# Routing of the third token block moved beside the first V phase, decode row work moved earlier, and cache score units redistributed over the phases

A Trainium2 kernel in raw Bass, reviewed for correctness before it was run.

## The reference

~~~python
import math
import jax, jax.numpy as jnp
from jax import lax
import numpy as np
D_MODEL = 1024
BATCH = 1
SEQ = 512
DEPTH = 1
DEC_BATCH = 8
DEC_SEQ = 1
PAST_LEN = 4096
PAGE_SIZE = 128
MLA_HEADS = 8
MLA_NOPE = 64
MLA_ROPE = 32
MLA_V = 64
KV_RANK = 128
ROPE_THETA = 10000.0
FOX_HEADS = 8
FOX_DIM = 64
D_MIX = MLA_HEADS * MLA_V + FOX_HEADS * FOX_DIM
Q_BLOCK = 128
SPLITS = (MLA_HEADS * MLA_NOPE, MLA_HEADS * MLA_ROPE, KV_RANK, MLA_ROPE,
          FOX_HEADS * FOX_DIM, FOX_HEADS * FOX_DIM, FOX_HEADS * FOX_DIM, FOX_HEADS)
D_IN_PROJ = MLA_HEADS * (MLA_NOPE + MLA_ROPE) + KV_RANK + MLA_ROPE + 3 * FOX_HEADS * FOX_DIM + FOX_HEADS
PEER_HEADS = 8
PEER_KEYS = 128
PEER_EXPERTS = PEER_KEYS * PEER_KEYS
PEER_DKEY = 256
PEER_TOPK = 16
PEER_BLOCK = 128
NORM_EPS = 1e-6
NEG_INF = -1e30
kernel_name = 'hybrid_mla_fox_peer_step'
def rmsnorm(x, g):
    x32 = x.astype(jnp.float32)
    y = x32 * lax.rsqrt(jnp.mean(x32 * x32, axis=-1, keepdims=True) + NORM_EPS)
    return (y * g.astype(jnp.float32)).astype(x.dtype)
def rope(x, pos):
    half = MLA_ROPE // 2
    inv = jnp.power(ROPE_THETA, -jnp.arange(half, dtype=jnp.float32) / half)
    ang = pos.astype(jnp.float32)[:, None] * inv
    if x.ndim == 4:
        ang = ang[:, None, :]
    cos, sin = jnp.cos(ang), jnp.sin(ang)
    x32 = x.astype(jnp.float32)
    x1, x2 = x32[..., :half], x32[..., half:]
    return jnp.concatenate([x1 * cos - x2 * sin, x1 * sin + x2 * cos], axis=-1).astype(x.dtype)
def causal_block_attention(q_parts, k_parts, v, q_pos, k_pos, scale, c_q=None, c_k=None):
    B, T, H, _ = q_parts[0].shape
    qb = min(Q_BLOCK, T)
    nb = T // qb
    def blocks(a):
        return jnp.swapaxes(a.reshape((B, nb, qb) + a.shape[2:]), 0, 1)
    xs = (tuple(blocks(q) for q in q_parts), q_pos.reshape(nb, qb))
    if c_q is not None:
        xs = xs + (blocks(c_q),)
        ck = jnp.transpose(c_k, (0, 2, 1))[:, :, None, :]
    def one_block(args):
        qs, pos = args[0], args[1]
        s = None
        for qi, ki in zip(qs, k_parts):
            spec = 'bqhd,bsd->bhqs' if ki.ndim == 3 else 'bqhd,bshd->bhqs'
            term = jnp.einsum(spec, qi, ki, preferred_element_type=jnp.float32)
            s = term if s is None else s + term
        s = s * scale
        if c_q is not None:
            s = s + jnp.transpose(args[2].astype(jnp.float32), (0, 2, 1))[..., None] - ck
        mask = k_pos[None, :] <= pos[:, None]
        s = jnp.where(mask[None, None], s, NEG_INF)
        p = jax.nn.softmax(s, axis=-1)
        return jnp.einsum('bhqs,bshd->bqhd', p.astype(v.dtype), v)
    out = lax.map(one_block, xs)
    return jnp.swapaxes(out, 0, 1).reshape(B, T, H, v.shape[-1])
def token_mixers(xn, past, w_in, b_forget, g_q_nope, g_q_pe, g_ckv, g_k_pe, w_ukv, g_k_nope,
                 g_fox_q, g_fox_k, g_out_mla, g_out_fox, w_o):
    B, T, _ = xn.shape
    n_past = 0 if past is None else past[0].shape[1]
    pos = n_past + jnp.arange(T, dtype=jnp.int32)
    proj = jnp.einsum('btd,de->bte', xn, w_in)
    split_points = np.cumsum(SPLITS)[:-1].tolist()
    q_nope, q_pe, ckv, kpe, fq, fk, fv, f_logit = jnp.split(proj, split_points, axis=-1)
    q_nope = rmsnorm(q_nope.reshape(B, T, MLA_HEADS, MLA_NOPE), g_q_nope)
    q_pe = rope(rmsnorm(q_pe.reshape(B, T, MLA_HEADS, MLA_ROPE), g_q_pe), pos)
    ckv = rmsnorm(ckv, g_ckv)
    kpe = rope(rmsnorm(kpe, g_k_pe), pos)
    fq = rmsnorm(fq.reshape(B, T, FOX_HEADS, FOX_DIM), g_fox_q)
    fk = rmsnorm(fk.reshape(B, T, FOX_HEADS, FOX_DIM), g_fox_k)
    fv = fv.reshape(B, T, FOX_HEADS, FOX_DIM)
    logf = jax.nn.log_sigmoid((f_logit + b_forget).astype(jnp.float32))
    if past is None:
        ckv_all, kpe_all, fk_all, fv_all, logf_all = ckv, kpe, fk, fv, logf
    else:
        p_ckv, p_kpe, p_fk, p_fv, p_logf = past
        ckv_all = jnp.concatenate([p_ckv, ckv], axis=1)
        kpe_all = jnp.concatenate([p_kpe, kpe], axis=1)
        fk_all = jnp.concatenate([p_fk, fk], axis=1)
        fv_all = jnp.concatenate([p_fv, fv], axis=1)
        logf_all = jnp.concatenate([p_logf.astype(jnp.float32), logf], axis=1)
    S = n_past + T
    k_pos = jnp.arange(S, dtype=jnp.int32)
    kv = jnp.einsum('bsr,re->bse', ckv_all, w_ukv).reshape(B, S, MLA_HEADS, MLA_NOPE + MLA_V)
    k_nope = rmsnorm(kv[..., :MLA_NOPE], g_k_nope)
    v_mla = kv[..., MLA_NOPE:]
    o_mla = causal_block_attention((q_nope, q_pe), (k_nope, kpe_all), v_mla, pos, k_pos,
                                   (MLA_NOPE + MLA_ROPE) ** -0.5)
    c = jnp.cumsum(logf_all.astype(jnp.float32), axis=1)
    o_fox = causal_block_attention((fq,), (fk_all,), fv_all, pos, k_pos, FOX_DIM ** -0.5,
                                   c_q=c[:, n_past:], c_k=c)
    mixed = jnp.concatenate([rmsnorm(o_mla.reshape(B, T, MLA_HEADS * MLA_V), g_out_mla),
                             rmsnorm(o_fox.reshape(B, T, FOX_HEADS * FOX_DIM), g_out_fox)], axis=-1)
    out = jnp.einsum('bte,ed->btd', mixed, w_o)
    return out, (ckv, kpe, fk, fv, logf)
def peer_ffn(xn, w_peer_q, peer_sub_keys, peer_u, peer_v):
    B, T, D = xn.shape
    N = B * T
    n_blocks = -(-N // PEER_BLOCK)
    pad = n_blocks * PEER_BLOCK - N
    xf = jnp.pad(xn.reshape(N, D), ((0, pad), (0, 0))).reshape(n_blocks, PEER_BLOCK, D)
    def one_block(xb):
        q = jnp.einsum('td,de->te', xb, w_peer_q).reshape(PEER_BLOCK, PEER_HEADS, 2, PEER_DKEY // 2)
        s = jnp.einsum('thpc,hpkc->thpk', q, peer_sub_keys, preferred_element_type=jnp.float32)
        top_s, top_i = lax.top_k(s, PEER_TOPK)
        cand_s = (top_s[:, :, 0, :, None] + top_s[:, :, 1, None, :]).reshape(PEER_BLOCK, PEER_HEADS, PEER_TOPK * PEER_TOPK)
        cand_i = (top_i[:, :, 0, :, None] * PEER_KEYS + top_i[:, :, 1, None, :]).reshape(PEER_BLOCK, PEER_HEADS, PEER_TOPK * PEER_TOPK)
        best_s, best_pos = lax.top_k(cand_s, PEER_TOPK)
        expert = jnp.take_along_axis(cand_i, best_pos, axis=-1)
        gate = jax.nn.softmax(best_s, axis=-1)
        u = peer_u[expert]
        act = jax.nn.gelu(jnp.einsum('thkd,td->thk', u, xb, preferred_element_type=jnp.float32), approximate=False)
        return jnp.einsum('thk,thkd->td', (gate * act).astype(peer_v.dtype), peer_v[expert])
    y = lax.map(one_block, xf).reshape(n_blocks * PEER_BLOCK, D)[:N]
    return y.reshape(B, T, D).astype(xn.dtype)
def decoder_layer(x, past, g_attn, w_in, b_forget, g_q_nope, g_q_pe, g_ckv, g_k_pe, w_ukv, g_k_nope,
                  g_fox_q, g_fox_k, g_out_mla, g_out_fox, w_o, g_ffn, w_peer_q, peer_sub_keys, peer_u, peer_v):
    mix, rows = token_mixers(rmsnorm(x, g_attn), past, w_in, b_forget, g_q_nope, g_q_pe, g_ckv, g_k_pe,
                             w_ukv, g_k_nope, g_fox_q, g_fox_k, g_out_mla, g_out_fox, w_o)
    h = x + mix
    y = h + peer_ffn(rmsnorm(h, g_ffn), w_peer_q, peer_sub_keys, peer_u, peer_v)
    return y, rows
def setup_inputs(seed: int = 0) -> dict:
    key = jax.random.key(seed)
    k = jax.random.split(key, 32)
    f32 = jnp.float32
    def nrm(i, shape, scale):
        return scale * jax.random.normal(k[i], shape, f32)
    def gain(i, shape):
        return 1.0 + 0.1 * jax.random.normal(k[i], shape, f32)
    n_pages = PAST_LEN // PAGE_SIZE
    n_used = DEC_BATCH * n_pages
    n_pool = n_used + n_used // 4
    page_table = jax.random.permutation(k[7], n_pool)[:n_used].reshape(DEC_BATCH, n_pages).astype(jnp.int32)
    pool = (DEPTH, n_pool, PAGE_SIZE)
    return {
        'x_prompt': nrm(0, (BATCH, SEQ, D_MODEL), 1.0),
        'x_sample': nrm(1, (DEC_BATCH, DEC_SEQ, D_MODEL), 1.0),
        'cache_mla_latent': nrm(2, pool + (KV_RANK,), 1.0),
        'cache_mla_kpe': nrm(3, pool + (MLA_ROPE,), 1.0),
        'cache_fox_k': nrm(4, pool + (FOX_HEADS, FOX_DIM), 1.0),
        'cache_fox_v': nrm(5, pool + (FOX_HEADS, FOX_DIM), 1.0),
        'cache_fox_logf': jax.nn.log_sigmoid(3.0 + jax.random.normal(k[6], pool + (FOX_HEADS,), f32)),
        'page_table': page_table,
        'g_attn': gain(8, (DEPTH, D_MODEL)),
        'w_in': nrm(9, (DEPTH, D_MODEL, D_IN_PROJ), D_MODEL ** -0.5),
        'b_forget': jnp.linspace(1.0, 6.0, FOX_HEADS, dtype=f32)[None, :] + nrm(10, (DEPTH, FOX_HEADS), 0.1),
        'g_q_nope': gain(11, (DEPTH, MLA_NOPE)),
        'g_q_pe': gain(12, (DEPTH, MLA_ROPE)),
        'g_ckv': gain(13, (DEPTH, KV_RANK)),
        'g_k_pe': gain(14, (DEPTH, MLA_ROPE)),
        'w_ukv': nrm(15, (DEPTH, KV_RANK, MLA_HEADS * (MLA_NOPE + MLA_V)), KV_RANK ** -0.5),
        'g_k_nope': gain(16, (DEPTH, MLA_NOPE)),
        'g_fox_q': gain(17, (DEPTH, FOX_DIM)),
        'g_fox_k': gain(18, (DEPTH, FOX_DIM)),
        'g_out_mla': gain(19, (DEPTH, MLA_HEADS * MLA_V)),
        'g_out_fox': gain(20, (DEPTH, FOX_HEADS * FOX_DIM)),
        'w_o': nrm(21, (DEPTH, D_MIX, D_MODEL), D_MIX ** -0.5),
        'g_ffn': gain(22, (DEPTH, D_MODEL)),
        'w_peer_q': nrm(23, (DEPTH, D_MODEL, PEER_HEADS * PEER_DKEY), D_MODEL ** -0.5),
        'peer_sub_keys': nrm(24, (DEPTH, PEER_HEADS, 2, PEER_KEYS, PEER_DKEY // 2), (PEER_DKEY // 2) ** -0.5),
        'peer_u': nrm(25, (DEPTH, PEER_EXPERTS, D_MODEL), D_MODEL ** -0.5),
        'peer_v': nrm(26, (DEPTH, PEER_EXPERTS, D_MODEL), PEER_HEADS ** -0.5),
    }
def reference(x_prompt, x_sample, cache_mla_latent, cache_mla_kpe, cache_fox_k, cache_fox_v, cache_fox_logf,
              page_table, g_attn, w_in, b_forget, g_q_nope, g_q_pe, g_ckv, g_k_pe, w_ukv, g_k_nope,
              g_fox_q, g_fox_k, g_out_mla, g_out_fox, w_o, g_ffn, w_peer_q, peer_sub_keys, peer_u, peer_v):
    def gather(cache):
        g = cache[page_table]
        return g.reshape((g.shape[0], g.shape[1] * g.shape[2]) + g.shape[3:])
    y_prompt, y_sample = x_prompt, x_sample
    prompt_rows, sample_rows = [], []
    for l in range(DEPTH):
        lw = (g_attn[l], w_in[l], b_forget[l], g_q_nope[l], g_q_pe[l], g_ckv[l], g_k_pe[l], w_ukv[l],
              g_k_nope[l], g_fox_q[l], g_fox_k[l], g_out_mla[l], g_out_fox[l], w_o[l], g_ffn[l],
              w_peer_q[l], peer_sub_keys[l], peer_u[l], peer_v[l])
        y_prompt, rows_p = decoder_layer(y_prompt, None, *lw)
        past = (gather(cache_mla_latent[l]), gather(cache_mla_kpe[l]), gather(cache_fox_k[l]),
                gather(cache_fox_v[l]), gather(cache_fox_logf[l]))
        y_sample, rows_s = decoder_layer(y_sample, past, *lw)
        prompt_rows.append(rows_p)
        sample_rows.append(rows_s)
    lat_p, kpe_p, fk_p, fv_p, lf_p = [jnp.stack([r[i] for r in prompt_rows]) for i in range(5)]
    lat_s, kpe_s, fk_s, fv_s, lf_s = [jnp.stack([r[i] for r in sample_rows]) for i in range(5)]
    return (y_prompt, y_sample, lat_p, kpe_p, fk_p, fv_p, lf_p, lat_s, kpe_s, fk_s, fv_s, lf_s)
_drawn_inputs = setup_inputs
def setup_inputs(seed=0):
    import zlib
    import numpy as np
    out = dict(_drawn_inputs(seed))
    spreads = {}
    factors = {}
    for name, (base, spread) in spreads.items():
        noise = np.random.default_rng([zlib.crc32(name.encode()), seed]).standard_normal(out[name].shape)
        drawn = base * np.exp(spread * noise) if base else spread * noise
        out[name] = __import__('jax').numpy.asarray(drawn.astype(out[name].dtype))
    for name, factor in factors.items():
        out[name] = (out[name] * factor).astype(out[name].dtype)
    return out
~~~

## The kernel before

This version passed the check below.

Parts that the change does not touch are left out, as marked.

~~~python
from contextlib import ExitStack
import numpy as np
import concourse.bass as bass
from concourse import mybir
ALU = mybir.AluOpType
ACT = mybir.ActivationFunctionType
AX = mybir.AxisListType
F32 = mybir.dt.float32
U32 = mybir.dt.uint32
I32 = mybir.dt.int32
P = 128
D = 1024
DC = D // P
T = 512
NB = T // P
BD = 8
PAST = 4096
PAGE = 128
NPG = PAST // PAGE
H = 8
NOPE = 64
RP = 32
VD = 64
R = 128
FD = 64
KM = NOPE + RP
KF = FD + 2
QW = H * (KM + KF)
WIN = 2472
PHEADS = 8
NHP = 2 * PHEADS
TOPK = 16
SLOTS = PHEADS * TOPK
EPS = 1e-6
S_MLA = float(KM) ** -0.5
S_FOX = float(FD) ** -0.5
NEG = -1e30
RING = 8
KU = 4
NU = 2 * NPG
NCH = 8
CW = PAST // NCH
K_U1, K_V1, K_U2, K_V2 = range(0, 17), range(17, 32), range(32, 60), range(60, 64)
S_U, S_V = 106, 119
V_V2, V_U3 = range(0, 17), range(17, NPG)
HPG = [4, 2, 1, 1]
NG = [16 // m for m in HPG]
GB = [sum(NG[:b]) for b in range(NB)]
NGROUPS = sum(NG)
TAIL_QPE, TAIL_CKV, TAIL_KPE, TAIL_F = 0, 256, 384, 416
TAIL = 424
G_QN, G_QPE, G_CKV, G_KPE, G_KN, G_FQ, G_FK, G_BF = 0, 64, 96, 224, 256, 320, 384, 448
GS = 456
C_ID, C_MASK, C_TRI, C_ONES, C_COS, C_SIN, C_DIM, C_IOTA, C_END = 0, 128, 256, 384, 512, 592, 672, 706, 722
E_HM, E_BT, E_B, E_VE, E_PAR, E_MOD, E_END = 0, 256, 384, 392, 1416, 1418, 1420
def build(nc, x_prompt, x_sample, w_in, w_k, w_v, w_kT, w_o, w_q, sub_keys, gains, g_cols, g_ffn, consts, dec_consts,
          pages, page_rows, kt_pool, kpe_pool, vn_pool, logf_pool, peer_u, peer_v,
          y_prompt, y_sample, lat_p, kpe_p, fk_p, fv_p, lf_p, lat_s, kpe_s, fk_s, fv_s, lf_s):
    ctx = ExitStack()
    with ctx:
        def sb(name, shape, dt=F32):
            return ctx.enter_context(nc.sbuf_tensor(name, shape, dt))
        def sem(name):
            return ctx.enter_context(nc.semaphore(name))
        h_dram = nc.dram_tensor("h_scratch", (NB * P + BD, D), F32, kind="Internal").ap()
        qs_dram = nc.dram_tensor("q_scratch", (BD, QW), F32, kind="Internal").ap()
        ks_dram = nc.dram_tensor("k_scratch", (BD, QW), F32, kind="Internal").ap()
        vs_dram = nc.dram_tensor("v_scratch", (BD, H * FD), F32, kind="Internal").ap()
        cs_dram = nc.dram_tensor("c_scratch", (BD, R), F32, kind="Internal").ap()
        KB = 256
        arena = sb("arena", [P, 184 * KB])
        def part(kib, n):
            a = int(kib * KB)
            return arena[:, a:a + n]
        KT = part(0, 16 * T).rearrange("p (h t) -> p h t", h=16)
        V = part(32, NB * D).rearrange("p (b n) -> p b n", b=NB)
        QT = [part(48 + 8 * b, 16 * P).rearrange("p (h t) -> p h t", h=16) for b in range(NB)]
# ... lines 78 to 104 left out
        SA = part(0, PAST)
        CB = part(16, 2 * 3 * CW).rearrange("p (i k n) -> p i k n", i=2, k=3)
# ... lines 107 to 118 left out
        KS = part(0, QW)[0:BD, :]
        QK = part(5.25, 16 * KM)[0:BD, :]
        QN = part(11.5, 1024)[0:BD, :]
        QS = part(16, QW)[0:BD, :]
# ... lines 123 to 125 left out
        WO_S = [16, 20, 24, 32, 36, 40, 44, 48]
        wo_s = [part(k, D) for k in WO_S]
        WQ_S = [160, 168, 176, 0, 8, 52, 60, 144]
# ... lines 129 to 143 left out
        LG = part(168, PAST)
# ... lines 145 to 148 left out
        QKB = [7, 5, 6, 7, 5, 6, 7, 5]
        KVB = [5, 5, 5, 5, 2]
        OPB = [5, 6, 6, 6]
        XB = [5, 2, 2, 2]
        RB = [[4, 5, 6, 4], [4, 5, 2, 3], [4, 5, 2, 3], [4, 5, 2, 3]]
# ... lines 154 to 187 left out
        ps = ctx.enter_context(nc.psum_tensor("ps", [P, 8, 512], F32))
# ... lines 189 to 193 left out
        PT = [x.rearrange("p (i n) -> p i n", i=2) for x in [hb[:, :]] + [part(172, 1024)] * 3]
# ... lines 195 to 256 left out
        xn2_done = sem("xn2_done")
        q_ps = sem("q_ps")
        q_done = sem("q_done")
        qr_done = sem("qr_done")
# ... lines 261 to 273 left out
        w_done = sem("w_done")
        w_ps = sem("w_ps")
        W_done = sem("W_done")
        y_done = sem("y_done")
        dm_done = sem("dm_done")
        s_mT = sem("s_mT")
        s_h = sem("s_h")
        s_gT = sem("s_gT")
        ssk_in = sem("ssk_in")
        gates_done = sem("gates_done")
        oL_done = sem("oL_done")
        oLT_ps = sem("oLT_ps")
        v_step = sem("v_step")
        a_step = sem("a_step")
        dec_in = sem("dec_in")
        k_in = [sem(f"k_in{i}") for i in range(KU)]
        k_used = sem("k_used")
        n_ps = sem("n_ps")
        sqd_done = sem("sqd_done")
        sqd_used = sem("sqd_used")
        abr_done = sem("abr_done")
        dq_done = sem("dq_done")
        d_ps = sem("d_ps")
        chunk_r0 = sem("chunk_r0")
        chunk_done = sem("chunk_done")
        lg_gathered = sem("lg_gathered")
        dq_in = sem("dq_in")
        s_sum = sem("s_sum")
        s_op = sem("s_op")
        s_xn = sem("s_xn")
        s_tr = sem("s_tr")
# ... lines 305 to 329 left out
        ROWS = [P] * NB + [BD]
        SBLK = NB
        PROJ_ORDER = [3, 2, 4, 0, 1]
        ORDER = [SBLK] + list(range(NB))
        def k_landed(n):
            r = n // KU + 1
            return 128 * r if n < NU else 128 * (NU // KU) + 64 * (r - NU // KU)
        def gcol(i):
            return 32 * (i % 4) + i // 4
        LAST_ROWS = []
        for k in range(P):
# ... lines 341 to 345 left out
        def row_of(kind, k):
            return 2 * P * (NB - 1) + P + LAST_ROWS.index((kind, k))
        def v_row(b, k):
            return 2 * P * b + P + k if b < NB - 1 else row_of("token", k)
        @block.sync
        def _(sp):
# ... lines 352 to 365 left out
            def store_rows(t):
# ... lines 367 to 375 left out
                sp.dma_start(outs[1], rp9[0:n, 8, :]).then_inc(rows_out, 16)
                kf = Kk[0:n, H * KM:].rearrange("p (h d) -> p h d", h=H)
                sp.dma_start(outs[2].rearrange("t (h d) -> t h d", h=H), kf[:, :, 0:FD]).then_inc(rows_out, 16)
                sp.dma_start(outs[3], fv).then_inc(rows_out, 16)
                sp.dma_start(outs[4], lf[0:n, b, :]).then_inc(rows_out, 16)
                if b == SBLK:
                    sp.dma_start(qs_dram, Qk[0:n, :]).then_inc(s_rows, 16)
                    sp.dma_start(ks_dram, Kk[0:n, :]).then_inc(s_rows, 16)
                    sp.dma_start(vs_dram, Vs[0:n, :]).then_inc(s_rows, 16)
                    sp.dma_start(cs_dram, ckvn[0:n, :]).then_inc(s_rows, 16)
# ... lines 386 to 407 left out
            sp.dma_start(h_dram[0:P, :], h_of[0]).then_inc(h_stored[0], 16)
            sp.wait_ge(q_ps, 1)
            load_wq_quarter(2)
            sp.wait_ge(q_ps, 2)
            load_wq_quarter(3)
            store_rows(4)
# ... lines 414 to 418 left out
            sp.dma_start(hb[:, :], x_prompt[3 * P:4 * P, :]).then_inc(x_in, 16)
            for b in (1, 2):
                sp.wait_ge(h_made, b + 1)
                sp.dma_start(h_dram[b * P:(b + 1) * P, :], h_of[b]).then_inc(h_stored[b], 16)
            sp.wait_ge(o_ps, NGROUPS)
            for c in (0, 1, 2, 3, 4, 5, 7):
                sp.dma_start(wq[:, c, :], w_q[:, c, :]).then_inc(wq_in, 16)
            sp.wait_ge(xn2_done, 3)
            sp.wait_ge(h_stored[1], 16)
            sp.wait_ge(h_stored[2], 16)
            sp.dma_start(wq[:, 6, :], w_q[:, 6, :]).then_inc(wq_in, 16)
            sp.wait_ge(op_ps, NB)
            sp.dma_start(skT, sub_keys).then_inc(sk_late_in, 16)
            sp.wait_ge(h_made, NB)
            sp.dma_start(h_dram[3 * P:4 * P, :], h_of[3]).then_inc(h_stored[3], 16)
            sp.wait_ge(sc_done, 4 * NB)
            sp.dma_start(dcon, dec_consts).then_inc(dec_in, 16)
            sp.dma_start(wkd, w_k).then_inc(dec_in, 16)
            sp.dma_start(wkTd, w_kT).then_inc(dec_in, 16)
            sp.dma_start(QS, qs_dram).then_inc(dec_in, 16)
            sp.dma_start(KS, ks_dram).then_inc(dec_in, 16)
            sp.dma_start(prow, page_rows).then_inc(dec_in, 16)
            sp.wait_ge(const2_in, 16 * 4)
            def load_unit(n):
                i, par, slot = n // 2 % NPG, n % 2, n % KU
                if n >= KU:
                    sp.wait_ge(k_used, n - KU + 1)
                for j in range(4):
                    e = i * 8 + par * 4 + j
                    pg = sp.value_load(ptab[0:1, e:e + 1], min_val=0, max_val=kt_pool.shape[0] - 1)
                    src = kt_pool if n < NU else vn_pool
                    sp.dma_start(kbuf[:, slot, j, :], src[bass.ds(pg, 1), :, :]
                                 .rearrange("a p n -> p (a n)")).then_inc(k_in[slot], 16)
                    if n < NU:
                        sp.dma_start(kpb[32 * j:32 * j + RP, slot, :], kpe_pool[bass.ds(pg, 1), :, :]
                                     .rearrange("a p n -> p (a n)")).then_inc(k_in[slot], 16)
# ... lines 455 to 483 left out
        def _(pool):
            def gather(table, index, q):
                pool.indirect_dma_start(ring[:, q % RING, :], None, table,
                                        bass.IndirectOffsetOnAxis(ap=index, axis=0)).then_inc(g[q % RING], 16)
            pool.wait_ge(q_ps, 4)
            def gather_logf(i):
                if i == 0:
# ... lines 491 to 496 left out
            for b in range(NB):
                if b:
                    pool.wait_ge(top_done, b + 1)
                for k in range(SLOTS):
                    if b == 0 and k % 32 == 0:
                        if k < 96:
                            pool.wait_ge(top_part, k // 32 + 1)
# ... lines 504 to 548 left out
        def _(act):
            steps = [0, 0, 0]
            LN_EXP = "natural_log_exp_and_others"
            act.preload_act_table_set(LN_EXP)
            def step(ins):
                steps[0] += 1
                ins.then_inc(a_step, 1)
                act.wait_ge(a_step, steps[0])
            def rms(n, hi, lo=0):
                steps[1] += 1
                act.wait_ge(rms_in, steps[1])
                step(nc.scalar.activation(lnv[0:n, lo:hi], ssv[0:n, lo:hi], ACT.Ln))
                nc.scalar.activation(r0v[0:n, lo:hi], lnv[0:n, lo:hi], ACT.Exp, scale=-0.5).then_inc(rms_out, 1)
            def x_squares(t):
                m = ROWS[ORDER[t]]
# ... lines 564 to 679 left out
            def copy_rows(b, i):
                act.wait_ge(q_ps, 4 * b + i + 1)
                nc.scalar.activation(qrows[:, 512 * i:512 * i + 512], ps[:, RB[b][i], :], ACT.Copy).then_inc(qr_done, 1)
            def copy_queries(b, i):
                if b == 0:
                    act.wait_ge(q_ps, i + 1)
                else:
                    act.wait_ge(qt_ps, 4 * (b - 1) + i + 1)
# ... lines 688 to 731 left out
            rms(P, 1)
            def route_copies(b):
                if b > 1:
                    copy_xT(b)
# ... lines 736 to 762 left out
            def close_tile(s):
                c, t = s // 4, s % 4
                act.wait_ge(sqd_used, 8 * (s + 1))
                if c >= 2 and t == 0:
                    act.wait_ge(chunk_done, c - 1)
                nc.scalar.activation(CB[:, c % 2, :, t * P:(t + 1) * P],
                                     ps[:, 4 + s % 2, 0:3 * P].rearrange("p (k n) -> p k n", k=3),
                                     ACT.Copy).then_inc(abr_done, 1)
                if t == 3:
                    act.wait_ge(abr_done, s + 1)
                    step(nc.scalar.activation(r0d[:, c % 2, :], CB[:, c % 2, 2, :], ACT.Ln, bias=dsm[:, 43:44],
                                              scale=1.0 / NOPE))
                    nc.scalar.activation(r0d[:, c % 2, :], r0d[:, c % 2, :], ACT.Exp,
                                         scale=-0.5).then_inc(chunk_r0, 1)
            def score_units(units):
                for n in units:
                    for q in range(4):
# ... lines 780 to 782 left out
                            act.wait_ge(sqd_used, m - 3)
                        nc.scalar.activation(squares[m % 4], ps[:, 2 + m % 2, :], ACT.Square).then_inc(sqd_done, 1)
                        if q == 1 and n % 2 == 0 and n != units[0]:
                            close_tile(n // 2 - 1)
                if units[-1] % 2:
                    close_tile(units[-1] // 2)
            def copy_probabilities(tiles):
                for s in tiles:
                    act.wait_ge(pd_ps, s + 2)
                    if s >= 2:
                        act.wait_ge(k_used, NU + 2 * s - 2)
                    nc.scalar.activation(pTd[:, s % 2, :], ps[:, 2 + s % 2, 0:P], ACT.Copy).then_inc(pd_done, 1)
            route_copies(1)
            gelu(0)
            load_h(0)
            gate_exp(1)
            route_copies(2)
            store_y(0)
            route_copies(3)
            act.wait_ge(dq_done, 1)
            act.wait_ge(d_ps, 1)
            nc.scalar.activation(qTd, ps[:, 6, 0:64].rearrange("p (c b) -> p c b", c=8), ACT.Copy)
            nc.scalar.activation(qpT8, ps[:, 6, 64:128].rearrange("p (c b) -> p c b", c=8), ACT.Copy).then_inc(d_sb, 1)
            score_units(K_U1)
            gelu(1)
            load_h(1)
            score_units(K_V1)
            gate_exp(2)
            score_units(K_U2[:4])
            store_y(1)
            score_units(K_U2[4:])
            gelu(2)
            load_h(2)
            score_units(K_V2)
            gate_exp(3)
            act.wait_ge(soft_max, 1)
# ... lines 819 to 853 left out
        def _(dve):
            count = {"step": 0, "rms": 0, "ssq": 0, "sq": 0}
            V_ = nc.vector
            def after(ins):
                count["step"] += 1
                ins.then_inc(v_step, 1)
                return count["step"]
            def step(ins):
                dve.wait_ge(v_step, after(ins))
            def rms(n, hi, lo=0):
                count["rms"] += 1
                dve.wait_ge(rms_out, count["rms"])
# ... lines 866 to 878 left out
            def bc(ap, n, h, d):
                return ap.unsqueeze(2).to_broadcast([n, h, d])
            def gb(a, n, h, d):
                return gs[0:n, a:a + d].unsqueeze(1).to_broadcast([n, h, d])
            dve.wait_ge(const_in, 16 * 3)
# ... lines 884 to 945 left out
            def queries_and_keys(t):
# ... lines 947 to 953 left out
                step(V_.tensor_reduce(ssv[0:n, 16:24], heads(s[0:n, 1024:1536], n), AX.X, ALU.add))
                V_.tensor_scalar(ssv[0:n, 0:24], ssv[0:n, 0:24], 1.0 / NOPE, EPS, ALU.mult, ALU.add).then_inc(rms_in, 1)
                rms(n, 24)
                V_.tensor_scalar(rv[0:n, 0:8], rv[0:n, 0:8], S_MLA, None, ALU.mult)
# ... lines 958 to 969 left out
                if b == SBLK:
                    V_.memset(q3f[0:n, :, FD + 1:FD + 2], 0.0)
                    V_.memset(k3f[0:n, :, FD:FD + 1], 0.0).then_inc(qk_done, 1)
                    return
                dve.wait_ge(c_ps, b + 1)
                cc = ps[:, 7, 256:256 + H].unsqueeze(2)
                V_.tensor_copy(q3f[:, :, FD + 1:FD + 2], cc)
                V_.tensor_scalar(k3f[:, :, FD:FD + 1], cc, -1.0, None, ALU.mult).then_inc(qk_done, 1)
            def copy_heads(b):
                for gi in range(1, 8, 2):
# ... lines 980 to 1066 left out
            def top16_of_two(two):
# ... lines 1068 to 1074 left out
                for i, (v, pos, src, rest) in enumerate(two):
                    dve.wait_ge(v_step, c[i])
                    c[i] = after(V_.max(v[:, 8:16], rest))
                for i, (v, pos, src, rest) in enumerate(two):
                    dve.wait_ge(v_step, c[i])
                    c[i] = after(V_.max_index(pos[:, 8:16], v[:, 8:16], rest))
                dve.wait_ge(v_step, c[1])
            def top_subkeys(b, scores, lo, hi):
                n = ROWS[b]
                for hp in range(lo, hi, 2):
                    top16_of_two([(topv[0:n, hp + i, :], topi[0:n, hp + i, :], scores(hp + i),
                                   mrep[0:n, i * P:(i + 1) * P]) for i in range(2)])
            def top_experts(b, lo=0, heads=PHEADS, done=top_done, between=None):
                n = ROWS[b]
                hp, m = slice(2 * lo, 2 * (lo + heads)), TOPK * heads
                own = slice(TOPK * lo, TOPK * lo + m)
                big = sc[0:n, b % 3, hp, :].rearrange("p g k -> p (g k)")
                b4 = big.rearrange("p (h a c) -> p h a c", h=heads, a=TOPK)
# ... lines 1093 to 1095 left out
                at = topi[0:n, hp].rearrange("p a b -> p (a b)")
                pos, hi = at[:, 0:m], at[:, m:2 * m]
                fpos = mrep[0:n, :].rearrange("p (i x) -> p i x", i=2)[:, :, 0:m]
                best = gate[0:n, b % 2, own]
# ... lines 1100 to 1110 left out
                if between:
                    between()
                step(V_.tensor_scalar(hi, pos, 4, None, ALU.logical_shift_right))
                V_.tensor_copy(fpos[:, 0, :], hi)
                step(V_.tensor_scalar(pos, pos, 15, None, ALU.bitwise_and))
                step(V_.tensor_copy(fpos[:, 1, :], pos))
                for i, dst in enumerate((eidf[0:n, own], fpos[:, 0, :])):
                    step(V_.tensor_tensor(b3, fpos[:, i, :].unsqueeze(2).to_broadcast([n, m, TOPK]), iota,
                                          ALU.is_equal))
# ... lines 1120 to 1123 left out
            def open_gates(b):
                n = ROWS[b]
                g3 = gate[0:n, b % 2, :].rearrange("p (h k) -> p h k", h=PHEADS)
                step(V_.tensor_copy(fz[0:n, 0, :].unsqueeze(2), g3[:, :, 0:1]))
                V_.tensor_tensor(g3, g3, bc(fz[0:n, 0, :], n, PHEADS, TOPK), ALU.subtract).then_inc(gexp_in, 1)
            def finish_gates(b):
                n = ROWS[b]
                g3 = gate[0:n, b % 2, :].rearrange("p (h k) -> p h k", h=PHEADS)
                dve.wait_ge(gexp_out, b + 1)
                step(V_.tensor_reduce(fz[0:n, 1, :], g3, AX.X, ALU.add))
                step(V_.reciprocal(fz[0:n, 2, :], fz[0:n, 1, :]))
                V_.tensor_tensor(g3, g3, bc(fz[0:n, 2, :], n, PHEADS, TOPK), ALU.mult).then_inc(gates_done, 1)
            def scores_of(b):
                return lambda hp: sc[:, b % 3, hp, :]
            def copy_idxT(b):
                n = ROWS[b]
                dve.wait_ge(idx_ps, b + 1)
                V_.tensor_copy((idxT if b < NB else idxS)[:, 0:n], ps[:, 7, 0:n]).then_inc(idxT_done, 1)
            def decode_queries_1():
                dve.wait_ge(dec_in, 96)
                m3 = heads(QK[:, 0:H * KM], BD)
                f3 = heads(QK[:, H * KM:H * KM + 512], BD)
                qm, km = heads(QS[:, 0:H * KM], BD), heads(KS[:, 0:H * KM], BD)
                qf, kf = heads(QS[:, H * KM:QW], BD), heads(KS[:, H * KM:QW], BD)
                V_.tensor_tensor(m3, qm, km, ALU.mult)
                step(V_.tensor_tensor(f3, qf[:, :, 0:FD], kf[:, :, 0:FD], ALU.mult))
                V_.tensor_reduce(dsm[0:BD, 8:16], m3, AX.X, ALU.add)
                V_.tensor_reduce(dsm[0:BD, 0:8], f3, AX.X, ALU.add)
                V_.tensor_copy(dsm[0:BD, 16:24], lf[0:BD, SBLK, :])
                V_.memset(dsm[0:BD, 24:32], 0.0)
                V_.memset(dsm[:, 43:44], EPS)
                V_.tensor_copy(heads(QN[:, 0:512], BD), qf[:, :, 0:FD])
                V_.tensor_tensor(heads(QN[:, 512:1024], BD), qm[:, :, 0:NOPE], gb(G_KN, BD, H, NOPE), ALU.mult)
                V_.memset(qz, 0.0)
                V_.memset(qpz, 0.0)
                V_.memset(qbd, 0.0).then_inc(dq_done, 1)
                dve.wait_ge(dq_done, 1)
                for i in range(2):
                    m = dsm[0:BD, 64 + 128 * i:192 + 128 * i].rearrange("p (b r) -> p b r", b=BD)
                    last = V_.tensor_tensor(m, dcon[0:BD, E_BT:E_BT + P].rearrange("p (b r) -> p b r", b=BD),
                                            dsm[0:BD, 16 * i:16 * i + 16].unsqueeze(1).to_broadcast([BD, BD, 16]),
                                            ALU.mult)
                last.then_inc(dq_in, 1)
            def decode_queries_2():
                dve.wait_ge(d_sb, 1)
                for half in range(2):
                    hs_ = slice(64 * half, 64 * half + 64)
                    last = V_.tensor_copy(qbd[hs_, :, 8 * half:8 * half + 8], qTd[hs_, 4:8, :])
# ... lines 1172 to 1191 left out
                last.then_inc(dq_done, 1)
            def u_dots(b, lo, hi, between):
                for k in range(lo, hi):
                    for f in between.get(k, []):
                        f()
# ... lines 1197 to 1200 left out
                    V_.tensor_tensor_reduce(rows, rows, x, 1.0, 0.0, ALU.mult, ALU.add,
                                            acc[:, k:k + 1]).then_inc(u_used, 1)
            def u_phase(b, between, first=0, last=None):
                u_dots(b, first, SLOTS, between)
                if last:
                    last()
# ... lines 1207 to 1212 left out
                V_.tensor_copy(Wd, ps[:, 7, 0:P].rearrange("p (j c) -> p j c", j=4)).then_inc(W_done, 1)
            def add_y(b):
                dve.wait_ge(v_used, P * (b + 1))
                dve.wait_ge(h_in, 16 * (b + 1))
# ... lines 1217 to 1247 left out
            def soften_2():
# ... lines 1249 to 1256 left out
                V_.tensor_copy(pself, ps[0:BD, 2, 256:384]).then_inc(dq_done, 1)
            def log_gate_rows():
                step(V_.tensor_copy(lgf, prow))
                step(V_.tensor_scalar(lgf, lgf, 16.0, dcon[:, E_MOD:E_MOD + 1], ALU.mult, ALU.add))
# ... lines 1261 to 1271 left out
            def attend(b, gi):
                max_scores(b, gi)
                if b == 1:
                    return
                if gi == 1:
                    mixture(b - 1)
                elif gi == 2:
                    mixture_mean()
                elif gi == 3:
                    mixture_scale(b - 1)
                elif gi == 5 and b == 3:
                    h_mean(1)
                elif gi == 6 and b == 2:
                    mixture_gain(1)
                elif gi == 7 and b == 3:
                    norm2(1)
                    mixture_gain(2)
# ... lines 1289 to 1310 left out
            u_dots(0, 46, 47, {})
            top_experts(0, 4, 2, top_part, lambda: attend(3, 3))
            attend(3, 4)
            for gi in range(5, 7):
# ... lines 1315 to 1323 left out
            mixture(3)
            u_dots(0, 79, 80, {})
            mixture_mean()
            keys_of_two(3, 1)
            mixture_scale(3)
            u_dots(0, 80, 81, {})
            h_mean(2)
            top_experts(0, 6, 2, top_done, lambda: (norm2(2), mixture_gain(3)))
            open_gates(0)
            beside_dots = {95: [lambda: add_x(3)], 97: [lambda: h_mean(3)], 99: [lambda: norm2(3)],
                           112: [lambda: finish_gates(0)], 119: [lambda: copy_idxT(0)]}
            u_phase(0, beside_dots, 81, zero_W)
            top_subkeys_of(1)
            top_experts(1)
            open_gates(1)
            u_phase(1, {8: [lambda: add_y(0)], 30: [lambda: copy_idxT(1)], 38: [lambda: finish_gates(1)],
                        54: [decode_queries_1], 60: [decode_queries_2], 66: [log_gate_rows]})
            combine_chunk(0)
            top_subkeys_of(2)
            top_experts(2)
            open_gates(2)
            combine_chunk(1)
            combine_chunk(2)
            u_phase(2, {4: [lambda: decays(0)], 6: [lambda: combine_chunk(3)], 8: [lambda: add_y(1)],
                        16: [lambda: copy_idxT(2)], 32: [lambda: finish_gates(2)], 46: [lambda: combine_chunk(4)],
                        56: [lambda: decays(1), total_decay], 78: [lambda: combine_chunk(5)],
                        112: [lambda: combine_chunk(6)]})
            top_subkeys_of(3)
            top_experts(3)
            open_gates(3)
            combine_chunk(7)
            soften_1()
            soften_2()
            u_phase(3, {8: [lambda: add_y(2)], 16: [lambda: copy_idxT(3)], 32: [lambda: finish_gates(3)]})
            dve.wait_ge(k_used, 4 * NPG)
            step(V_.scalar_tensor_tensor(oX, ps[:, 4, :], dsm[:, 41:42], dcon[:, E_VE:E_VE + 512], ALU.mult, ALU.mult))
# ... lines 1360 to 1383 left out
            dve.wait_ge(s_sc, 1)
            top_subkeys(SBLK, lambda hp: ps[0:BD, 2 + hp // 4, P * (hp % 4):P * (hp % 4) + P], 0, 16)
            top_experts(SBLK)
            open_gates(SBLK)
            finish_gates(SBLK)
            copy_idxT(SBLK)
            V_.tensor_copy(dsm[:, 56:64], ps[:, 7, 8:16]).then_inc(s_gT, 1)
            for k in range(BD):
# ... lines 1392 to 1407 left out
        def _(pe):
            T_ = nc.tensor
# ... lines 1410 to 1484 left out
            def turn(b, gi):
                G = GB[b] + gi
# ... lines 1487 to 1497 left out
            def values(b, gi):
                G = GB[b] + gi
# ... lines 1500 to 1512 left out
            def turn_mixture(b):
# ... lines 1514 to 1516 left out
                transposes(mx[b], (6, 7), P, m_tr)
            def project_out(b, lo=0, hi=2 * DC):
                if lo == 0:
                    pe.wait_ge(mixT_done, b + 1)
# ... lines 1521 to 1601 left out
            heads_turned(2)
            beside = [[lambda: scores(0, 0)],
                      [lambda: turn(0, 0), lambda: scores(0, 1)],
                      [lambda: values(0, 0), lambda: turn(0, 1), lambda: scores(0, 2)],
                      [lambda: values(0, 1), lambda: turn(0, 2), lambda: scores(0, 3)],
                      [lambda: values(0, 2), lambda: turn(0, 3)],
                      [lambda: values(0, 3)]]
            for m in range(4 * 5):
                c, i = 4 + m // 5, PROJ_ORDER[m % 5]
                if m % 3 == 0 and m // 3 < len(beside):
                    for f in beside[m // 3]:
                        f()
# ... lines 1614 to 1623 left out
            expand_latents(NB)
            def turn_rows(b):
                pe.wait_ge(xn2_done, b + 1)
                if b > 1:
                    pe.wait_ge(sc_done, 4 * b)
                transposes(xn2[:, b, :], (XB[b], XB[b] + 1), P, tr_ps)
            def queries(i, lo, hi):
                if i == 0:
                    pe.wait_ge(xnT2_done, 1)
                    pe.wait_ge(sk_in, 16)
                if i == 3:
                    pe.wait_ge(sc_done, 1)
                pe.wait_ge(wq_first_in[i], 16)
                for hp in range(lo, hi):
                    for c in range(DC):
                        last = T_.matmul(ps[:, RB[0][i], P * hp:P * hp + P],
                                         wq_quarter[i % 2][:, c, P * hp:P * hp + P], xT2[:, c * P:(c + 1) * P],
                                         start=(c == 0), stop=(c == DC - 1))
                if hi == 4:
                    last.then_inc(q_ps, 1)
            def query_rows(b, i):
                if i == 0:
                    pe.wait_ge(xnT2_done, b + 1)
                    pe.wait_ge(wq_in, 16 * DC)
                for c in range(DC):
                    last = T_.matmul(ps[:, RB[b][i], :], xT2[:, c * P:(c + 1) * P], wq[:, c, 512 * i:512 * i + 512],
                                     start=(c == 0), stop=(c == DC - 1))
                last.then_inc(q_ps, 1)
            def turn_queries(b, i):
                pe.wait_ge(qr_done, 4 * (b - 1) + i + 1)
                for hp in range(4 * i, 4 * i + 4):
                    last = T_.transpose(ps[:, RB[b][i], P * (hp % 4):P * (hp % 4) + P], qrows[:, P * hp:P * hp + P],
                                        ident)
                last.then_inc(qt_ps, 1)
            def subkey_scores(b, i):
                pe.wait_ge(q_done, 4 * b + i + 1)
                if b == 1 and i == 0:
                    pe.wait_ge(sk_late_in, 16)
                for hp in range(4 * i, 4 * i + 4):
                    last = T_.matmul(ps[:, RB[b][i], P * (hp % 4):P * (hp % 4) + P], (qpT if b else qpT_first)[:, hp, :],
                                     (skT if b else skT_first)[:, hp, :], start=True, stop=True)
                last.then_inc(sc_ps, 1)
            turn_rows(0)
            queries(0, 0, 4)
            queries(1, 0, 1)
            subkey_scores(0, 0)
            queries(1, 1, 4)
            queries(2, 0, 1)
            subkey_scores(0, 1)
            queries(2, 1, 4)
            queries(3, 0, 1)
            subkey_scores(0, 2)
            queries(3, 1, 4)
            subkey_scores(0, 3)
            turn_heads(3, range(8))
            heads_turned(3)
            scores(1, 0)
            order = [(b, gi) for b in range(1, NB) for gi in range(NG[b])]
            for x, (b, gi) in enumerate(order):
                if x + 1 < len(order):
                    scores(*order[x + 1])
                turn(b, gi)
                if x:
                    values(*order[x - 1])
                if b > 1 and gi == 4:
                    turn_mixture(b - 1)
                if b > 1 and 7 <= gi < 15:
                    project_out(b - 1, 2 * (gi - 7), 2 * (gi - 7) + 2)
            values(*order[-1])
            turn_rows(1)
            turn_mixture(3)
            project_out(3)
# ... lines 1696 to 1703 left out
            def turn_w(b):
                pe.wait_ge(w_done, b + 1)
                pe.wait_ge(idxT_done, b + 1)
                T_.transpose(ps[:, 7, 0:P], acc[:, :], ident).then_inc(w_ps, 1)
            def v_phase(b, between={}, beside=None):
                pe.wait_ge(W_done, b + 1)
                if b:
# ... lines 1711 to 1838 left out
            def value_units(tiles):
                for s in tiles:
                    value_unit(2 * s)
                    value_unit(2 * s + 1)
            def step_beside(units, first, k):
                i, o = (k - first) // 8, (k - first) % 8
                if 0 <= i < len(units) and o % 2 == 0:
                    score_step(units[i], o // 2, i > 0)
                if k == P - 1:
                    end_unit(units[-1])
            def route(b):
                if b > 1:
                    turn_rows(b)
                query_rows(b, 0)
                query_rows(b, 1)
                turn_queries(b, 0)
                query_rows(b, 2)
                turn_queries(b, 1)
                if b == 1:
                    turn_idx(0)
                subkey_scores(b, 0)
                query_rows(b, 3)
                turn_queries(b, 2)
                subkey_scores(b, 1)
                turn_queries(b, 3)
                subkey_scores(b, 2)
                subkey_scores(b, 3)
            def late_scores(k):
                i, o = k // 8, k % 8
                if i < len(K_V2) and o % 2 == 0:
                    score_step(K_V2[i], o // 2, i > 0)
                if k == 8 * len(K_V2):
                    end_unit(K_V2[-1])
            route(1)
            turn_w(0)
            v_phase(0)
            route(2)
            turn_idx(1)
            route(3)
            turn_decode_queries()
            absorb_decode_queries()
            pe.wait_ge(dq_done, 2)
            score_units(K_U1)
            turn_w(1)
            v_phase(1, {}, lambda k: step_beside(K_V1, 8, k))
            turn_idx(2)
            score_units(K_U2)
            turn_w(2)
            values_at = {60 + 2 * i: lambda v=2 * V_V2[0] + i: value_unit(v) for i in range(2 * len(V_V2))}
            v_phase(2, {56: open_values, **values_at}, late_scores)
            turn_idx(3)
            value_units(V_U3)
# ... lines 1891 to 1906 left out
            def project_s(i):
# ... lines 1908 to 1913 left out
                if i == 1:
                    last.then_inc(s_op, 1)
            def queries_s(lo, hi):
                if lo == 0:
                    pe.wait_ge(s_xT, 1)
                    pe.wait_ge(swq_in, 16 * DC)
                for c in range(lo, hi):
                    for j in range(4):
                        last = T_.matmul(ps[32 * j:32 * j + BD, 6, :], xTs[:, c, :], wq_s[c][:, 512 * j:512 * j + 512],
                                         start=(c == 0), stop=(c == DC - 1), tile_position=(0, 32 * j),
                                         skip_group_check=True)
                if hi == DC:
                    last.then_inc(s_q, 1)
            def turn_queries_s():
# ... lines 1928 to 1971 left out
_OUTS = [
# ... lines 1973 to 1975 left out
_FLAT = [(T, D), (BD, D), (T, R), (T, RP), (T, H * FD), (T, H * FD), (T, H),
         (BD, R), (BD, RP), (BD, H * FD), (BD, H * FD), (BD, H)]
_NAMES = ["y_prompt", "y_sample", "lat_p", "kpe_p", "fk_p", "fv_p", "lf_p", "lat_s", "kpe_s", "fk_s", "fv_s", "lf_s"]
# ... lines 1979 to 2042 left out
def kernel(**inputs):
# ... lines 2044 to 2047 left out
    args = {k: nc.dram_tensor(k, a.shape, mybir.dt.from_np(a.dtype), kind="ExternalInput").ap()
            for k, a in arrays.items()}
    for name, shape in zip(_NAMES, _FLAT):
        args[name] = nc.dram_tensor(name, shape, F32, kind="ExternalOutput").ap()
# ... lines 2052 to 2055 left out
~~~

## The change

The change fills idle TensorE time in the first V phase by issuing block 2's query and sub-key matmuls in fifteen pieces between the token matmuls. The sample's query and key rows get their own semaphore, `dec_rows_in`, and load once the last `wq` read is done, so VectorE can form the decode products earlier in `u_phase(1)`. With decode starting sooner, more cache score units go into the first score window: `K_U1` grows from 17 units to 20 and the later ranges shift to match.

~~~diff
--- before.py
+++ after.py
@@ -39,9 +39,9 @@
 KU = 4
 NU = 2 * NPG
 NCH = 8
 CW = PAST // NCH
-K_U1, K_V1, K_U2, K_V2 = range(0, 17), range(17, 32), range(32, 60), range(60, 64)
+K_U1, K_V1, K_U2, K_V2 = range(0, 20), range(20, 35), range(35, 60), range(60, 64)
 S_U, S_V = 106, 119
 V_V2, V_U3 = range(0, 17), range(17, NPG)
 HPG = [4, 2, 1, 1]
 NG = [16 // m for m in HPG]
@@ -285,8 +285,9 @@
         oLT_ps = sem("oLT_ps")
         v_step = sem("v_step")
         a_step = sem("a_step")
         dec_in = sem("dec_in")
+        dec_rows_in = sem("dec_rows_in")
         k_in = [sem(f"k_in{i}") for i in range(KU)]
         k_used = sem("k_used")
         n_ps = sem("n_ps")
         sqd_done = sem("sqd_done")
@@ -430,14 +431,15 @@
             sp.wait_ge(op_ps, NB)
             sp.dma_start(skT, sub_keys).then_inc(sk_late_in, 16)
             sp.wait_ge(h_made, NB)
             sp.dma_start(h_dram[3 * P:4 * P, :], h_of[3]).then_inc(h_stored[3], 16)
+            sp.wait_ge(q_ps, 4 * NB)
+            sp.dma_start(QS, qs_dram).then_inc(dec_rows_in, 16)
+            sp.dma_start(KS, ks_dram).then_inc(dec_rows_in, 16)
             sp.wait_ge(sc_done, 4 * NB)
             sp.dma_start(dcon, dec_consts).then_inc(dec_in, 16)
             sp.dma_start(wkd, w_k).then_inc(dec_in, 16)
             sp.dma_start(wkTd, w_kT).then_inc(dec_in, 16)
-            sp.dma_start(QS, qs_dram).then_inc(dec_in, 16)
-            sp.dma_start(KS, ks_dram).then_inc(dec_in, 16)
             sp.dma_start(prow, page_rows).then_inc(dec_in, 16)
             sp.wait_ge(const2_in, 16 * 4)
             def load_unit(n):
                 i, par, slot = n // 2 % NPG, n % 2, n % KU
@@ -794,10 +796,10 @@
                     nc.scalar.activation(pTd[:, s % 2, :], ps[:, 2 + s % 2, 0:P], ACT.Copy).then_inc(pd_done, 1)
             route_copies(1)
             gelu(0)
             load_h(0)
+            route_copies(2)
             gate_exp(1)
-            route_copies(2)
             store_y(0)
             route_copies(3)
             act.wait_ge(dq_done, 1)
             act.wait_ge(d_ps, 1)
@@ -1138,23 +1140,27 @@
             def copy_idxT(b):
                 n = ROWS[b]
                 dve.wait_ge(idx_ps, b + 1)
                 V_.tensor_copy((idxT if b < NB else idxS)[:, 0:n], ps[:, 7, 0:n]).then_inc(idxT_done, 1)
-            def decode_queries_1():
-                dve.wait_ge(dec_in, 96)
+            def decode_rows():
+                dve.wait_ge(dec_rows_in, 32)
                 m3 = heads(QK[:, 0:H * KM], BD)
                 f3 = heads(QK[:, H * KM:H * KM + 512], BD)
                 qm, km = heads(QS[:, 0:H * KM], BD), heads(KS[:, 0:H * KM], BD)
                 qf, kf = heads(QS[:, H * KM:QW], BD), heads(KS[:, H * KM:QW], BD)
                 V_.tensor_tensor(m3, qm, km, ALU.mult)
                 step(V_.tensor_tensor(f3, qf[:, :, 0:FD], kf[:, :, 0:FD], ALU.mult))
+                V_.tensor_copy(heads(QN[:, 0:512], BD), qf[:, :, 0:FD])
+                V_.tensor_tensor(heads(QN[:, 512:1024], BD), qm[:, :, 0:NOPE], gb(G_KN, BD, H, NOPE), ALU.mult)
+            def decode_queries_1():
+                dve.wait_ge(dec_in, 64)
+                m3 = heads(QK[:, 0:H * KM], BD)
+                f3 = heads(QK[:, H * KM:H * KM + 512], BD)
                 V_.tensor_reduce(dsm[0:BD, 8:16], m3, AX.X, ALU.add)
                 V_.tensor_reduce(dsm[0:BD, 0:8], f3, AX.X, ALU.add)
                 V_.tensor_copy(dsm[0:BD, 16:24], lf[0:BD, SBLK, :])
                 V_.memset(dsm[0:BD, 24:32], 0.0)
                 V_.memset(dsm[:, 43:44], EPS)
-                V_.tensor_copy(heads(QN[:, 0:512], BD), qf[:, :, 0:FD])
-                V_.tensor_tensor(heads(QN[:, 512:1024], BD), qm[:, :, 0:NOPE], gb(G_KN, BD, H, NOPE), ALU.mult)
                 V_.memset(qz, 0.0)
                 V_.memset(qpz, 0.0)
                 V_.memset(qbd, 0.0).then_inc(dq_done, 1)
                 dve.wait_ge(dq_done, 1)
@@ -1335,10 +1341,10 @@
             u_phase(0, beside_dots, 81, zero_W)
             top_subkeys_of(1)
             top_experts(1)
             open_gates(1)
-            u_phase(1, {8: [lambda: add_y(0)], 30: [lambda: copy_idxT(1)], 38: [lambda: finish_gates(1)],
-                        54: [decode_queries_1], 60: [decode_queries_2], 66: [log_gate_rows]})
+            u_phase(1, {8: [lambda: add_y(0)], 12: [lambda: copy_idxT(1)], 16: [lambda: finish_gates(1)],
+                        38: [decode_rows], 43: [decode_queries_1], 49: [decode_queries_2], 54: [log_gate_rows]})
             combine_chunk(0)
             top_subkeys_of(2)
             top_experts(2)
             open_gates(2)
@@ -1640,16 +1646,17 @@
                                          wq_quarter[i % 2][:, c, P * hp:P * hp + P], xT2[:, c * P:(c + 1) * P],
                                          start=(c == 0), stop=(c == DC - 1))
                 if hi == 4:
                     last.then_inc(q_ps, 1)
-            def query_rows(b, i):
-                if i == 0:
+            def query_rows(b, i, lo=0, hi=DC):
+                if i == 0 and lo == 0:
                     pe.wait_ge(xnT2_done, b + 1)
                     pe.wait_ge(wq_in, 16 * DC)
-                for c in range(DC):
+                for c in range(lo, hi):
                     last = T_.matmul(ps[:, RB[b][i], :], xT2[:, c * P:(c + 1) * P], wq[:, c, 512 * i:512 * i + 512],
                                      start=(c == 0), stop=(c == DC - 1))
-                last.then_inc(q_ps, 1)
+                if hi == DC:
+                    last.then_inc(q_ps, 1)
             def turn_queries(b, i):
                 pe.wait_ge(qr_done, 4 * (b - 1) + i + 1)
                 for hp in range(4 * i, 4 * i + 4):
                     last = T_.transpose(ps[:, RB[b][i], P * (hp % 4):P * (hp % 4) + P], qrows[:, P * hp:P * hp + P],
@@ -1868,12 +1875,19 @@
                 if i < len(K_V2) and o % 2 == 0:
                     score_step(K_V2[i], o // 2, i > 0)
                 if k == 8 * len(K_V2):
                     end_unit(K_V2[-1])
+            def route_beside(b, first, every):
+                pieces = [lambda: turn_rows(b), lambda: query_rows(b, 0, 0, 4), lambda: query_rows(b, 0, 4),
+                          lambda: query_rows(b, 1, 0, 4), lambda: query_rows(b, 1, 4), lambda: turn_queries(b, 0),
+                          lambda: query_rows(b, 2, 0, 4), lambda: query_rows(b, 2, 4),
+                          lambda: (turn_queries(b, 1), subkey_scores(b, 0)), lambda: query_rows(b, 3, 0, 4),
+                          lambda: query_rows(b, 3, 4), lambda: (turn_queries(b, 2), subkey_scores(b, 1)),
+                          lambda: turn_queries(b, 3), lambda: subkey_scores(b, 2), lambda: subkey_scores(b, 3)]
+                return {first + every * i: f for i, f in enumerate(pieces)}
             route(1)
             turn_w(0)
-            v_phase(0)
-            route(2)
+            v_phase(0, route_beside(2, 10, 7))
             turn_idx(1)
             route(3)
             turn_decode_queries()
             absorb_decode_queries()
~~~

## The check

The check is the build for the chip, then a run in the instruction-level simulator with its race detector on. The run must end, and the outputs must be finite and agree with the reference within bounds. The ways it can end:

A. it passes
B. a data race: two accesses to the same memory (SBUF, PSUM or DRAM) that nothing orders, a PSUM bank conflict among them
C. a semaphore race: a wait that different increments can meet, or an increment or clear that is not ordered with a wait and can change what the wait sees
D. deadlock or hang: instructions wait on each other for ever, whether the build finds the cycle, the simulator stops, or the run times out
E. NaN or inf turns up in an output or on the way
F. wrong values: finite, but they differ from the reference by more than the check allows
G. a read of memory that was never written or still holds another tile's data, or an access out of bounds
H. the build refuses the kernel: no space, an operand or instruction that the hardware rules do not allow, or a check of the builder such as low-precision accumulation
I. the chip stops the program with an error

## The review, before the run

**Routing beside `v_phase(0)`.** The pieces keep the order of `route(2)`, and the last lands at k = 10 + 7·14 = 108, below 128.
- `RB[2]` is banks 4, 5, 2, 3 and `XB[2]` gives 2 and 3. Later V phases already run score work in banks 2 to 5, so the V output is elsewhere.
- The split `query_rows` starts at c = 0, stops at c = 7 and increments `q_ps` only when `hi == DC`, so it still adds four per block.
- ScalarE now runs `route_copies(2)` before `gate_exp(1)`. Otherwise it would sit behind VectorE's `open_gates(1)` while TensorE needs its copies. `sc[:, 2]` is a separate third of `sc` from the block VectorE is sorting.

**Decode rows.** `q_ps` totals 4 + 3·4 = 16, so `sp.wait_ge(q_ps, 4 * NB)` follows the last read of `wq`. Chunk 6 of `wq` waits for the h blocks, which fits `wq` starting at 0 KiB with KS, QK, QN and QS inside it. The layout line of `wq` is not shown, so this keeps a little risk.
- `dec_in` now gets four increments of 16, and 64 is awaited. `dec_rows_in` gets two, and 32 is awaited.
- The `step` on f3 orders m3 and f3 before the reductions. The QN writes precede the `dq_done` increment on the same in-order engine.

**`u_phase(1)` schedule.** `add_y(0)` at 8 waits for all 128 V rows, so `copy_idxT(1)` at 12 cannot overwrite indices that are still in use. `finish_gates(1)` at 16 needs `gate_exp(1)`, which ScalarE reaches before `store_y(0)`. `decode_rows` at 38 needs `route(3)`, which depends on nothing later in VectorE's stream.

**Score ranges: the least trusted place.** `CB` has two chunk slots, and a chunk is four tiles or eight units. `close_tile(s)` guards reuse with `if c >= 2 and t == 0: act.wait_ge(chunk_done, c - 1)`.

With the old `range(0, 17)`, the last close inside `K_U1` came at n = 16: `close_tile(7)`, the end of chunk 1. Unit 16 is even, so no trailing close followed. Both slots were full and no `chunk_done` wait had been reached.

With `range(0, 20)`, n = 18 satisfies `q == 1 and n % 2 == 0 and n != units[0]` and calls `close_tile(8)`. There c = 2 and t = 0, so ScalarE waits for `chunk_done >= 1`. Only `combine_chunk(0)` can supply that, and VectorE calls it after `u_phase(1, ...)` returns.

`u_phase` ends with `V_.tensor_copy(Wd, ps[:, 7, 0:P]...).then_inc(W_done, 1)`, the copy of the transposed weights. The lines just before it are omitted. No other call between the phases produces `W_done`, so the copy belongs to `u_phase` and must await `w_ps`.

- VectorE, in the tail of `u_phase(1)`, needs `turn_w(1)` on TensorE.
- TensorE issues `turn_w(1)` after `score_units(K_U1)`. Units 18 and 19 need squares that ScalarE has not produced.
- `turn_w(1)` also waits for `w_done` 2, which needs `gelu(1)`. ScalarE runs that after `score_units(K_U1)`.
- ScalarE is held in `close_tile(8)` waiting for `combine_chunk(0)` on VectorE.

The cycle is closed, and no other producer of `chunk_done` is visible. Speed cannot resolve it, because program order fixes it on all three engines. In the old version tile 8 closed inside `K_V1`, after `gelu(1)` and `turn_w(1)`, so VectorE could leave the phase.

Numerics are unchanged; the same products are only moved.

Chances: A 4%, B 4%, C 1%, D 87%, E 1%, F 1%, G 1%, H 1%, I 0%.

Forecast: D.

## The result

The version deadlocked.

~~~text
DeadlockException: Deadlock detected!
simulate(): machine quiescent with 42 timeline(s) still parked — deadlock:
  core 0 I-10471: parked on SemWait { wait: SyncWait { sync_type: semaphore, id: 195, ant_name: Some("v_used"), wait_mode: sem_ge_imm, wait_value: Some(129), wait_reg: None }, receive_overhead_ns: 8 }
  core 0 I-14333: parked on SemWait { wait: SyncWait { sync_type: semaphore, id: 225, ant_name: Some("chunk_done"), wait_mode: sem_ge_imm, wait_value: Some(1), wait_reg: None }, receive_overhead_ns: 8 }
  core 0 I-14335: parked on DeviceAcquire { device: Engine { engine: Activation, component: WAIT_STAGE }, role: OTHER, parts: DeviceParts { mask: 65535, mode: 0 } }
  core 0 I-17034: parked on SemWait { wait: SyncWait { sync_type: semaphore, id: 196, ant_name: Some("gelu_done"), wait_mode: sem_ge_imm, wait_value: Some(2), wait_reg: None }, receive_overhead_ns: 7 }
  core 0 I-17036: parked on DeviceAcquire { device: Engine { engine: DVE, component: WAIT_STAGE }, role: OTHER, parts: DeviceParts { mask: 65535, mode: 0 } }
  core 0 I-1940: parked on SemWait { wait: SyncWait { sync_type: semaphore, id: 217, ant_name: Some("k_used"), wait_mode: sem_ge_imm, wait_value: Some(20), wait_reg: None }, receive_overhead_ns: 0 }
  core 0 I-21686: parked on DeviceAcquire { device: Engine { engine: PE, component: WAIT_STAGE }, role: OTHER, parts: DeviceParts { mask: 65535, mode: 0 } }
  core 0 I-21686: parked on SemWait { wait: SyncWait { sync_type: semaphore, id: 219, ant_name: Some("sqd_done"), wait_mode: sem_ge_imm, wait_value: Some(75), wait_reg: None }, receive_overhead_ns: 29 }
  core 0 I-21688: parked on DeviceAcquire { device: Engine { engine: PE, component: WAIT_STAGE }, role: OTHER, parts: DeviceParts { mask: 65535, mode: 0 } }
  core 0 I-21690: parked on DeviceAcquire { device: Engine { engine: PE, component: WAIT_STAGE }, role: OTHER, parts: DeviceParts { mask: 65535, mode: 0 } }
  core 0 I-21691: parked on DeviceAcquire { device: Engine { engine: PE, component: WAIT_STAGE }, role: OTHER, parts: DeviceParts { mask: 65535, mode: 0 } }
  core 0 I-21692: parked on DeviceAcquire { device: Engine { engine: PE, component: WAIT_STAGE }, role: OTHER, parts: DeviceParts { mask: 65535, mode: 0 } }
  core 0 I-21693: parked on DeviceAcquire { device: Engine { engine: PE, component: WAIT_STAGE }, role: OTHER, parts: DeviceParts { mask: 65535, mode: 0 } }
  core 0 I-21695: parked on DeviceAcquire { device: Engine { engine: PE, component: WAIT_STAGE }, role: OTHER, parts: DeviceParts { mask: 65535, mode: 0 } }
[cut]
~~~

## The repair

A later version passed the same check. Against the failing version:

~~~diff
--- before.py
+++ after.py
@@ -1337,20 +1337,20 @@
             top_experts(0, 6, 2, top_done, lambda: (norm2(2), mixture_gain(3)))
             open_gates(0)
             beside_dots = {95: [lambda: add_x(3)], 97: [lambda: h_mean(3)], 99: [lambda: norm2(3)],
                            112: [lambda: finish_gates(0)], 119: [lambda: copy_idxT(0)]}
             u_phase(0, beside_dots, 81, zero_W)
             top_subkeys_of(1)
             top_experts(1)
             open_gates(1)
             u_phase(1, {8: [lambda: add_y(0)], 12: [lambda: copy_idxT(1)], 16: [lambda: finish_gates(1)],
-                        38: [decode_rows], 43: [decode_queries_1], 49: [decode_queries_2], 54: [log_gate_rows]})
-            combine_chunk(0)
+                        38: [decode_rows], 43: [decode_queries_1], 49: [decode_queries_2], 54: [log_gate_rows],
+                        98: [lambda: combine_chunk(0)]})
             top_subkeys_of(2)
             top_experts(2)
             open_gates(2)
             combine_chunk(1)
             combine_chunk(2)
             u_phase(2, {4: [lambda: decays(0)], 6: [lambda: combine_chunk(3)], 8: [lambda: add_y(1)],
                         16: [lambda: copy_idxT(2)], 32: [lambda: finish_gates(2)], 46: [lambda: combine_chunk(4)],
                         56: [lambda: decays(1), total_decay], 78: [lambda: combine_chunk(5)],
                         112: [lambda: combine_chunk(6)]})
~~~

## Why

The fault lies between two lists that must agree: the score units that ScalarE runs before `gelu(1)`, and the place where VectorE calls `combine_chunk(0)`. The change altered the first and left the second alone.

**ScalarE, in code order:** `score_units(K_U1)`, then `gelu(1)`. With `K_U1 = range(0, 20)`, unit 18 is even and is not `units[0]`, so at q = 1 it calls `close_tile(8)`. There s = 8 gives c = 2 and t = 0, and `if c >= 2 and t == 0: act.wait_ge(chunk_done, c - 1)` waits for 1. `CB` has two chunk slots, so chunk 2 needs chunk 0's slot back.

**VectorE, in code order:** `u_phase(1, ...)`, then `combine_chunk(0)`. It is parked on `gelu_done` at 2, and by count that value belongs to `gelu(1)`.

So ScalarE waits, ahead of `gelu(1)`, for VectorE's `combine_chunk(0)`. VectorE waits, ahead of `combine_chunk(0)`, for ScalarE's `gelu(1)`. Neither can move, at any speed.

The message fits in numbers:
- `chunk_done` is awaited at 1, as the line above gives.
- `sqd_done` is awaited at 75. ScalarE makes one increment per unit and q: 18 · 4 = 72 for units 0 to 17, plus q = 0 and q = 1 of unit 18. That is 74, so TensorE wants the next one, which lies after the blocked `close_tile(8)`.
- `k_used` is awaited at 20. By `sp.wait_ge(k_used, n - KU + 1)` this is the load of unit 23 waiting until unit 19 is used.
- `v_used` is awaited at 129. `add_y` shows 128 per block, so this is the first V row of block 1. `v_phase(1)` comes after `score_units(K_U1)` and `turn_w(1)` on TensorE.

The last three follow from the cycle and are not part of it. TensorE's scoring waits for `pe.wait_ge(dq_done, 2)`, so VectorE had already passed `decode_queries_2` at k = 49 of `u_phase(1)`. That places its `gelu_done` wait after that step, and the repair's success at k = 98 suggests that it is later still.

Before the change `K_U1` ended at unit 16. Its last close was tile 7, in chunk 1, which has no `chunk_done` wait. Tile 8 closed at unit 18 inside `K_V1`, after `gelu(1)`.

**Repair.** `combine_chunk(0)` moves from after `u_phase(1)` to `98: [lambda: combine_chunk(0)]` inside it. It now precedes the `gelu_done` wait in VectorE's order. Chunk 0 can be made without anything from the far side of the block: `close_tile(3)`, which makes the first `chunk_r0` increment, runs at unit 8. This cures the cycle. The wait in `close_tile` and the two slots stay, so nothing is merely hidden from the check.

The repair keeps `range(0, 20)`, `dec_rows_in`, `decode_rows`, the split `query_rows`, `route_beside` and the swapped `gate_exp(1)`, and it passes. None of them is a fault by itself; `range(0, 20)` fails when `combine_chunk(0)` comes after `u_phase(1)`.

Returning the ranges to their old values should also break the cycle (not run). By the code `range(0, 18)` would not, because odd unit 17 ends with `close_tile(8)` (not run).

The bodies of `gelu` and `combine_chunk` and most of the end of `u_phase` are left out. That `combine_chunk(0)` makes the first `chunk_done` increment, and exactly where `gelu_done` is awaited, are therefore inferred from the counts and from the repair.

## On a chip

Yes, it would hang on a chip: two in-order engines each wait on a semaphore that only the other's later code raises, and no timing changes that. The Trainium skill's "Debugging Trainium Hangs" names an unsatisfiable set of semaphore waits as a cause of hangs, and by that page the runtime would report the execution timeout as `NRT_TIMEOUT` or as status 1204; no chip run is shown.

## The review in hindsight

The review was right. The deciding step was to run both ranges through `close_tile` with real numbers: "There c = 2 and t = 0, so ScalarE waits for `chunk_done >= 1`." It then placed the only call that could supply this after `u_phase(1, ...)`. The comparison with the old range, where tile 8 closed inside `K_V1`, explained why the earlier version passed.

The cycle it drew is longer than the one that stopped the run. It wrote that VectorE "needs `turn_w(1)` on TensorE" through the wait before `W_done`. The tool shows VectorE parked sooner, on `gelu_done` at 2, so ScalarE and VectorE close the cycle alone and TensorE only hangs on it. The review had the ingredient, "`w_done` 2, which needs `gelu(1)`", but presented it as an extra reason. Most of the tail of `u_phase` was left out, so the exact wait could not be read.

One detail can be made exact: "Units 18 and 19 need squares that ScalarE has not produced". By count, two of unit 18's four had been produced.

## What to carry to other kernels

When work units move from one phase to another, recompute for the new ranges which iteration first meets a buffer-reuse wait. Then check that the engine freeing the buffer does so before it waits for anything that comes later in the waiter's code. A range that ends just short of a ring's first reuse, here unit 16 with two chunk slots of eight units, can be a correctness limit although it looks like a tuning number. Check the trailing flush of a range too, since an odd end can reach the wait earlier than the main loop does.
